# A change to a kernel

A Trainium2 kernel in Tile. Each change is traced through the code before it is run; then its result is given, and at the end why.

## The inputs

From the reference program:

~~~python
D_MODEL = 1024
BATCH = 1
SEQ = 1024
DEPTH = 2
GRID_W = 64
CTX_LEN = 256
D_FF = 4 * D_MODEL
EPS = 1e-6
N_EVEN = (DEPTH + 1) // 2
N_ODD = DEPTH // 2
MLSTM_HEADS = 6
MLSTM_DH = 128
D_A = MLSTM_HEADS * MLSTM_DH
D_B = D_MODEL - D_A
FNET_GROUPS = 4
FNET_GC = D_B // FNET_GROUPS
MLSTM_CHUNK = 64
QK_CONV_W = 3
EVEN_IN = 4 * D_A + 4 * MLSTM_HEADS + D_B
DIFF_HEADS = 6
DIFF_DH = 64
DIFF_DV = 2 * DIFF_DH
D_C = DIFF_HEADS * DIFF_DV
D_D = D_MODEL - D_C
CONV_W = 31
ODD_IN = 3 * D_C + 2 * D_D
Q_BLOCK = 128
ROPE_BASE = 10000.0
kernel_name = "hybrid_mlstm_fnet_diffattn_conformer_dit"
_first_inputs = setup_inputs
_narrow_inputs = setup_inputs
~~~

The reference program's inputs, by name, type and shape:

~~~text
x: float32 [1, 1024, 1024]
c: float32 [1, 1024]
ctx: float32 [1, 256, 1024]
c_ctx: float32 [1024]
w_mod: float32 [2, 1024, 6144]
b_mod: float32 [2, 6144]
g_norm: float32 [2, 2, 1024]
w_in_even: float32 [1, 1024, 3352]
b_gate: float32 [1, 24]
w_qk_conv: float32 [1, 3, 1536]
g_mlstm_head: float32 [1, 768]
w_out_even: float32 [1, 1024, 1024]
w_in_odd: float32 [1, 1024, 2816]
lam_p: float32 [1, 4, 64]
g_subln: float32 [1, 128]
w_dw: float32 [1, 31, 256]
g_conv_ln: float32 [1, 256]
b_conv_ln: float32 [1, 256]
w_out_odd: float32 [1, 1024, 1024]
w_ff1: float32 [2, 1024, 4096]
w_ff2: float32 [2, 4096, 1024]
g_final: float32 [1024]
~~~

## The kernel

This version passes the check below. Parts that the changes do not touch are left out, as marked.

~~~python
import math
from contextlib import ExitStack, nullcontext
import numpy as np
import concourse.bass as bass
from concourse import mybir
from concourse.masks import make_identity
F32 = mybir.dt.float32
F32R = mybir.dt.float32r
AF = mybir.ActivationFunctionType
ALU = mybir.AluOpType
PSUM = bass.MemoryType.PSUM
DRAM = bass.MemoryType.DRAM
ADD, SUB, MUL, MAX, MIN = ALU.add, ALU.subtract, ALU.mult, ALU.max, ALU.min
P = 128
D = 1024
KT = D // P
T_LAT, T_CTX = 1024, 256
NTOK = T_LAT + T_CTX
NCH = NTOK // P
EPS = 1e-6
TBS = [(0, 512), (512, 512), (1024, 256)]
HB = 3
V_C, V_CC, V_GN, V_BM, V_CONV, V_GH, V_GS, V_DW, V_LNG, V_LNB, V_GF = (
    0, 8, 16, 48, 144, 180, 186, 187, 249, 251, 253)
NVEC = 261
def body(tc, A, out):
    with ExitStack() as es:
        trunk(tc, es, A, out)
def flat(t):
    return t.rearrange("p a b c -> p (a b c)")
def trunk(tc, es, A, out):
    nc = tc.nc
    act, dve, pool, pe, sp = nc.scalar, nc.vector, nc.gpsimd, nc.tensor, nc.sync
    cst = es.enter_context(tc.tile_pool(name="cst", bufs=1))
    wp = es.enter_context(tc.tile_pool(name="wp", bufs=1))
    ap_ = es.enter_context(tc.tile_pool(name="acts", bufs=1))
    psa = es.enter_context(tc.tile_pool(name="psa", bufs=3, space=PSUM))
    psb_stack = es.enter_context(ExitStack())
    cur = {"psb": psb_stack.enter_context(tc.tile_pool(name="psb", bufs=4, space=PSUM))}
    dram = es.enter_context(tc.tile_pool(name="dram", bufs=1, space=DRAM))
    def f(ap):
        return ap.bitcast(F32)
    ident = cst.tile([P, P], F32, name="ident")
    make_identity(nc, ident)
    ones = cst.tile([P, P], F32, name="ones")
    nc.any.memset(ones, 1.0)
    oneD = cst.tile([P, 1], F32, name="oneD")
    nc.any.memset(oneD, 1.0 / D)
    vec = cst.tile([P, NVEC], F32, name="vec")
    sp.dma_start(vec, A["vec"])
    def col(i):
        return vec[:, i:i + 1]
    def acc(w=512):
        t = psa.tile([P, 512], F32, tag="acc", name="acc")
        return t[:, :w]
    def aux(name="aux"):
        return cur["psb"].tile([P, 512], F32, tag="aux", name=name)
    def lone():
        return cur["psb"].tile([P, 512], F32, tag="lone", bufs=1, name="lone")
    def wstage(src, shape):
        st = wp.tile([P, 1024], F32, tag="st", bufs=3, name="st")
        n = int(np.prod(shape))
        v = st[:, :n]
        if len(shape) == 2:
            v = v.rearrange("p (a b) -> p a b", b=shape[1])
        sp.dma_start(v, src)
        return v
    nsplit = [0]
    def wsplit(v, shape, pl=None, tag="wa", bufs=3):
        pl = pl or wp
        n = int(np.prod(shape))
        hi = pl.tile([P, 1024], F32R, tag=tag + "h", bufs=bufs, name=tag + "h")[:, :n]
        lo = pl.tile([P, 1024], F32R, tag=tag + "l", bufs=bufs, name=tag + "l")[:, :n]
        if len(shape) == 2:
            hi = hi.rearrange("p (a b) -> p a b", b=shape[1])
            lo = lo.rearrange("p (a b) -> p a b", b=shape[1])
        act.copy(hi, v)
        dve.tensor_sub(lo, v, f(hi))
        return hi, lo
    def wload(src, shape, pl=None, tag="wa", bufs=3):
        return wsplit(wstage(src, shape), shape, pl, tag, bufs)
    def actpair(tb, pl=None, pre="a", bufs=(32, 16)):
        pl = pl or ap_
        w = TBS[tb][1]
        t, b = (pre + "5", bufs[0]) if w == 512 else (pre + "2", bufs[1])
        hi = pl.tile([P, w], F32R, tag=t, bufs=b, name=t)
        lo = pl.tile([P, w], F32R, tag=t, bufs=b, name=t)
        return hi, lo
    def mm3(ps, lhs, rhs, first, last):
        (lh, ll), (rh, rl) = lhs, rhs
        pe.matmul(ps, lh, rh, start=first, stop=False)
        pe.matmul(ps, lh, rl, start=False, stop=False)
        pe.matmul(ps, ll, rh, start=False, stop=last)
    def proj(ps, w, h, order=range(KT)):
        for n, k in enumerate(order):
            mm3(ps, (w[0][:, k, :], w[1][:, k, :]), h[k], n == 0, n == KT - 1)
    sT = cst.tile([P, KT, 32], F32, name="sT")
    nc.any.memset(sT, 0.0)
    th = cst.tile([P, 16], F32, name="th")
    act.activation(th, vec[:, V_C:V_C + 16], AF.Tanh, scale=0.5)
    cs_ = cst.tile([P, 16], F32, name="cs_")
# ... lines 102 to 104 left out
    mod = cst.tile([P, 2, 6, 8, 2], F32, name="mod")
    def mod_steps(l, ch, st_fn, nt=8):
        ps = lone()
        for t0 in range(0, 8, nt):
            for k in range(KT):
                st = st_fn(A["w_mod"][l, k, :, ch, t0 * P:(t0 + nt) * P])
                v = st.rearrange("p (t j i) -> p t j i", j=4, i=32)
                for j in range(4):
                    pe.matmul(ps[32 * j:32 * j + 32, t0 * 32:(t0 + nt) * 32], sT[:, k, :], v[:, :, j, :],
                              start=(k == 0), stop=(k == KT - 1), tile_position=(0, 32 * j))
                if k < KT - 1 or t0 + nt < 8:
                    yield
        mt = cst.tile([P, 256], F32, tag="mt", bufs=1, name="mt")
        dve.transpose(mt, ps[:, 0:256])
        b = vec[:, V_BM + (l * 6 + ch) * 8:V_BM + (l * 6 + ch) * 8 + 8]
        for s in range(2):
            dve.tensor_add(mod[:, l, ch, :, s], mt[:, s:256:32], b)
        yield
    def mod_chunk(l, ch, st_fn):
        for _ in mod_steps(l, ch, st_fn):
            pass
    AB = cst.tile([P, 4, 8, 2], F32, name="AB")
    def mod_affine(l, n):
        g = vec[:, V_GN + (2 * l + n) * 8:V_GN + (2 * l + n) * 8 + 8]
        for s in range(2):
            dve.scalar_tensor_tensor(AB[:, 2 * l + n, :, s], mod[:, l, 3 * n + 1, :, s], 1.0, g, ADD, MUL)
    def sq_acc(tmp, x, k, tot):
        w = x.shape[-1]
        if k == 0:
            act.activation(tot[:, :w], x, AF.Square)
        else:
            s = tmp()
            act.activation(s[:, :w], x, AF.Square)
            dve.tensor_add(tot[:, :w], tot[:, :w], s[:, :w])
    nhalf = cst.tile([P, 4], F32, name="nhalf")
    nc.any.memset(nhalf, -0.5)
    def rstd_of(tot, w, scale_col, aux=aux):
        n = w // P
        pr = aux()
        for j in range(n):
            pe.matmul(pr[:, j:j + 1], tot[:, j * P:(j + 1) * P], scale_col, start=True, stop=True)
        r4 = cst.tile([P, 4], F32, tag="r4", bufs=2, name="r4")
        dve.tensor_scalar(r4[:, :n], pr[:, :n], EPS, None, ADD)
        q4 = cst.tile([P, 4], F32, tag="q4", bufs=2, name="q4")
        pool.tensor_tensor(q4[:, :n], r4[:, :n], nhalf[:, :n], ALU.pow)
        dg = cst.tile([P, 4, P], F32, tag="dg", bufs=1, name="dg")
        for j in range(n):
            dve.tensor_scalar(dg[:, j, :], ident, q4[:, j:j + 1], None, MUL)
        pe.matmul(pr[:, :w], ones, dg[:, :n, :], start=True, stop=True)
        return pr
    def norm_apply(tmp, x, r, l, n, k, s, tb):
        w = x.shape[-1]
        t = tmp()[:, :w]
        b = mod[:, l, 3 * n, k, s:s + 1]
        dve.scalar_tensor_tensor(t, x, AB[:, 2 * l + n, k, s:s + 1], r[:, :w], MUL, MUL)
        hi, lo = actpair(tb)
        act.activation(hi, t, AF.Identity, bias=b)
        dve.scalar_tensor_tensor(lo, t, b, f(hi), ADD, SUB)
        return hi, lo
    hT = {}
    with tc.tile_pool(name="start", bufs=1) as p0, tc.tile_pool(name="startw", bufs=1) as p0w:
        xs = {(k, tb): p0.tile([P, TBS[tb][1]], F32, name=f"x{k}_{tb}") for tb in (0, 1, 2) for k in range(KT)}
        def tmp():
            return p0.tile([P, 512], F32, tag="tmp", bufs=8, name="tmp")
        def st0(src):
            t = p0w.tile([P, 1024], F32, tag="wm", bufs=6, name="wm")
            sp.dma_start(t, src)
            return t
        def load_xs(tb):
            o, w = TBS[tb]
            for k in range(KT):
                sp.dma_start(xs[k, tb], A["xT"][:, k, o:o + w])
        load_xs(0)
        mod_chunk(0, 1, st0)
        wgf = [wload(A["w_gf"][:, a:b, :], (b - a, 280)) for a, b in ((0, 3), (3, 6), (6, 8))]
        mod_chunk(0, 0, st0)
        load_xs(1)
        load_xs(2)
        mod_affine(0, 0)
        for tb in (0, 1, 2):
            o, w = TBS[tb]
            tot = p0.tile([P, 512], F32, tag="tot", bufs=2, name="tot")
            for k in range(KT):
                sq_acc(tmp, xs[k, tb], k, tot)
            r = rstd_of(tot, w, oneD)
            for k in range(KT):
                hT[k, tb] = norm_apply(tmp, xs[k, tb], r, 0, 0, k, 1 if tb == 2 else 0, tb)
    rb = dram.tile([3, NCH, 2, 2, 2, P], F32, name="rb")
    dc = dram.tile([12, NCH], F32, name="dc")
    hraw = dram.tile([6, P, NTOK], F32, name="hraw")
    og = dram.tile([6, P, NTOK], F32, name="og")
    yf = dram.tile([2, P, NTOK], F32, name="yf")
    csw = cst.tile([P, 3, NCH, 12], F32, name="csw")
    decb = cst.tile([P, 12, NCH], F32, name="decb")
    cwh = cst.tile([P, 36], F32, name="cwh")
    dve.tensor_scalar(cwh, vec[:, V_CONV:V_CONV + 36], 0.5, None, MUL)
    ghh = cst.tile([P, 6], F32, name="ghh")
    dve.tensor_scalar(ghh, vec[:, V_GH:V_GH + 6], 0.5, None, MUL)
    def tok(c):
        tb, off = (c // 4, c % 4 * P) if c < 8 else (2, (c - 8) * P)
        return tb, off
    QS = P ** -0.5
    with ExitStack() as em, ExitStack() as eg:
        pm = em.enter_context(tc.tile_pool(name="mixa", bufs=1, reuse_waits="tile"))
        pf4 = eg.enter_context(tc.tile_pool(name="four", bufs=1, side="right", reuse_waits="tile"))
        pg = eg.enter_context(tc.tile_pool(name="gate", bufs=1, reuse_waits="tile"))
        G = pf4.tile([P, NCH, 24], F32, name="G")
        chd = pg.tile([P, 2, P], F32, name="chd")
        sp.dma_start(chd, A["chd"])
        bg = pf4.tile([P, 24], F32, name="bg")
        sp.dma_start(bg, A["b_gate"].partition_broadcast(P))
        fh = pf4.tile([P, NCH, 256], F32R, name="fh")
        fl = pf4.tile([P, NCH, 256], F32R, name="fl")
        for c in range(NCH):
            tb, off = tok(c)
            ps = acc(280)
# ... lines 221 to 228 left out
        LI = pg.tile([P, NCH, 64], F32, name="LI")
        LF = pg.tile([P, NCH, 64], F32, name="LF")
# ... lines 231 to 236 left out
        def g12(name):
            return pg.tile([P, NCH, 2, 6], F32, name=name)
# ... lines 239 to 252 left out
        def rows(name):
            return pg.tile([64, NTOK], F32, name=name)
        RI, RF, M, F_ = rows("RI"), rows("RF"), rows("M"), rows("F_")
        for src, dst in ((LI, RI), (LF, RF)):
# ... lines 257 to 262 left out
        def rv(t, a, b):
            return t[32:64, b - 1::-1] if a == 0 else t[32:64, b - 1:a - 1:-1]
        def scan(o, d0, d1, init, op0, op1):
            dve.tensor_tensor_scan(o, d0, d1, init, op0, op1)
# ... lines 267 to 274 left out
        mn, mp, fl_, dcy = (pg.tile([64, NCH], F32, name=n) for n in ("mn", "mp", "fl_", "dcy"))
# ... lines 276 to 286 left out
        dve.tensor_sub(fl_, fl_, mn)
        def ch(t):
            return t.rearrange("p (c t) -> p c t", t=P)
        def columns(q, src):
            for c0 in (0, 8):
                n = min(8, NCH - c0)
                ps = aux("pst")
                for c in range(c0, c0 + n):
                    pe.transpose(ps[:, (c - c0) * 64:(c - c0 + 1) * 64], src[:, c * P:(c + 1) * P],
                                 ident[0:64, 0:64])
                v = ps[:, :n * 64].rearrange("p (c d x) -> p c d x", d=2, x=32)
                dve.tensor_copy(csw[:, q, c0:c0 + n, :].rearrange("p c (d x) -> p c d x", d=2),
                                v[:, :, :, 0:6])
        def to_rb(kind, t):
            for d in range(2):
                for g in range(3):
                    a = 32 * d + 2 * g
                    sp.dma_start(rb[g, :, kind, d].rearrange("c h t -> h c t"), ch(t)[a:a + 2])
# ... lines 305 to 313 left out
        for q, src in ((2, M), (0, RI), (1, RF)):
# ... lines 315 to 318 left out
        def qk_tile(dst, h, hh, wcol):
            w = wload(A["w_qk0"][wcol], (KT, P))
            u = pm.tile([P, NTOK + 4], F32, tag="u", bufs=1, name="u")
# ... lines 322 to 328 left out
            for tb, (o, n) in enumerate(TBS):
                b = o if tb < 2 else o + 2
                y = pm.tile([P, 512], F32, tag="cy", bufs=2, name="cy")[:, :n]
                t = pm.tile([P, 512], F32, tag="ct", bufs=2, name="ct")[:, :n]
# ... lines 333 to 338 left out
        def qk_proj(g, which):
            t = {}
            for tb, (o, n) in enumerate(TBS):
                tg, b = ("qk5", 6) if n == 512 else ("qk2", 3)
                t[tb] = pm.tile([P, 2, n], F32, tag=tg, bufs=b, name=tg)
            for hh in range(2):
                qk_tile(t, 2 * g + hh, hh, 6 * which + 2 * g + hh)
            return t
        k0 = qk_proj(0, 1)
# ... lines 348 to 355 left out
        def chan(zs, W, o0):
            n = W // 2
            for m in range(2):
                z0, y1 = (pm.tile([P, 512], F32, tag="ct", bufs=2, name="ct") for _ in range(2))
                z1, y0 = (pm.tile([P, 512], F32, tag="cy", bufs=2, name="cy") for _ in range(2))
# ... lines 361 to 376 left out
        for m in range(2):
            for k in range(2):
                mm3(zc[m][:, :256], (fh[:, 8 + k, m * P:(m + 1) * P], fl[:, 8 + k, m * P:(m + 1) * P]),
                    (th_[:, k, :], tl_[:, k, :]), k == 0, k == 1)
        chan([(z[:, 0:P], z[:, P:256]) for z in zc], T_CTX, T_LAT)
        eg.close()
        pb = em.enter_context(tc.tile_pool(name="mixb", bufs=1, reuse_waits="tile"))
        def v_proj0(g):
            v = {}
            wv = [wload(A["w_v0"][g][:, a:a + 4, :], (4, 256)) for a in (0, 4)]
            for c in (9, 8, 7, 6, 5, 4, 3, 2, 1, 0):
                tb, off = tok(c)
                ps = acc(256)
                for kk in range(KT):
                    w = wv[kk // 4]
                    mm3(ps, tuple(t[:, off:off + P] for t in hT[kk, tb]),
                        (w[0][:, kk % 4, :], w[1][:, kk % 4, :]), kk == 0, kk == KT - 1)
                v[c] = pb.tile([P, 2, P + 1], F32, tag="v", bufs=13, name="v")
                nc.any.memset(v[c][:, :, P:P + 1], 1.0)
                act.copy(v[c][:, :, 0:P], ps.rearrange("p (h d) -> p h d", d=P))
            return v
        def pv3(t):
            return t[:, 0:2 * (P + 1)].rearrange("p (h d) -> p h d", d=P + 1)
        def stm(src):
            t = pb.tile([P, 512], F32, tag="stm", bufs=2, name="stm")
            sp.dma_start(t, src)
            return t
        def all_mods():
            for l, c in [(0, 2), (0, 4), (0, 3), (0, 5)] + [(1, c) for c in (1, 0, 2, 4, 3, 5)]:
                yield from mod_steps(l, c, stm, 4)
        mods = all_mods()
        def mods_on(n):
            for _ in range(n):
                next(mods, None)
        def st_update(g, c, d, k, v, old):
            tb, off = tok(c)
            pk = aux("pk")
            kw = pb.tile([P, 2, P], F32, tag="kw", bufs=2, name="kw")
            for hh in range(2):
                pe.transpose(pk[:, hh * P:(hh + 1) * P], k[tb][:, hh, off:off + P], ident)
            for hh in range(2):
                j = 6 * d + 2 * g + hh
                act.activation(kw[:, hh, :], pk[:, hh * P:(hh + 1) * P], AF.Copy, scale=csw[:, 1, c, j:j + 1])
            pu = aux("pu")
            for hh in range(2):
                pe.matmul(pv3(pu)[:, hh, :], kw[:, hh, :], v[c][:, hh, :], start=True, stop=True)
            new = pb.tile([P, 2, P + 1], F32, tag="c" + "fb"[d], bufs=(3, 10)[d], name="c" + "fb"[d])
            if old is None:
                act.copy(new, pv3(pu))
            else:
                for hh in range(2):
                    j = 6 * d + 2 * g + hh
                    dve.scalar_tensor_tensor(new[:, hh, :], old[:, hh, :], decb[:, j, c:c + 1], pv3(pu)[:, hh, :],
                                             MUL, ADD)
            return new
        def mlstm(g, q, k, v):
# ... lines 433 to 441 left out
            for c in order_f:
                tb, off = tok(c)
                bc = pb.tile([P, 2, 2, 2, P], F32, tag="bc", bufs=2, name="bc")
                sp.dma_start(bc, rb[g, c].partition_broadcast(P))
                E = pb.tile([P, 2, 2, P], F32, tag="E", bufs=2, name="E")
# ... lines 447 to 458 left out
                qs = pb.tile([P, 2, 2, P], F32, tag="qs", bufs=2, name="qs")
# ... lines 460 to 475 left out
                dd = pb.tile([P, 2, 2], F32, tag="dd", bufs=2, name="dd")
# ... lines 477 to 480 left out
                ht = pb.tile([P, 2, P], F32, tag="ht", bufs=2, name="ht")
                jk = pb.tile([P, P], F32, tag="jk", bufs=1, name="jk")
                ss = pb.tile([P, 2], F32, tag="ss", bufs=2, name="ss")
# ... lines 484 to 489 left out
                rs = pb.tile([P, 2], F32, tag="rs", bufs=2, name="rs")
                pool.tensor_tensor(rs, ss, nhalf[:, 0:2], ALU.pow)
                ph = aux("ph")
                ho = pb.tile([P, 2, P], F32, tag="ho", bufs=2, name="ho")
                for hh in range(2):
                    dve.tensor_scalar(ht[:, hh, :], ht[:, hh, :], rs[:, hh:hh + 1], None, MUL)
                    pe.transpose(ph[:, hh * P:(hh + 1) * P], ht[:, hh, :], ident)
                    act.activation(ho[:, hh, :], ph[:, hh * P:(hh + 1) * P], AF.Copy,
                                   scale=ghh[:, 2 * g + hh:2 * g + hh + 1])
                mods_on(3)
                sp.dma_start(hraw[2 * g:2 * g + 2, :, c * P:(c + 1) * P].rearrange("h p t -> p h t"), ho)
        def o_tile(w, h, tb):
            o, n = TBS[tb]
            ps = acc(n)
            proj(ps, w, [hT[k, tb] for k in range(KT)])
            t = pm.tile([P, 512], F32, tag="ct", bufs=2, name="ct")[:, :n]
            act.activation(t, ps, AF.Tanh, scale=0.5)
            sp.dma_start(og[h, :, o:o + n], t)
        qk = (q0, k0)
        for g in range(3):
            v = v_proj0(g)
            mlstm(g, *qk, v)
            if g < 2:
                k0 = qk_proj(g + 1, 1)
                qk = (qk_proj(g + 1, 0), k0)
        mods_on(160)
        mod_affine(0, 1)
        mod_affine(1, 0)
        mod_affine(1, 1)
        for h in range(3):
            w = wload(A["w_o0"][h], (KT, P))
            for tb in (0, 1, 2):
                o_tile(w, h, tb)
        wo = [wload(A["w_o0"][h], (KT, P)) for h in (3, 4, 5)]
        for tb in (0, 1, 2):
            for h in (3, 4, 5):
                o_tile(wo[h - 3], h, tb)
    def strm(tb):
        return 1 if tb == 2 else 0
    class Res:
        def __init__(self, l, tmp):
            self.l, self.tmp, self.x, self.tot, self.bank = l, tmp, {}, {}, lone
        def update(self, ps, ch, fo, tb, norm, seg=None):
            xt, s = self.x[fo, tb], strm(tb)
            if seg:
                xt = xt[:, seg[1]:seg[1] + seg[2]]
            with tc.high_priority():
                dve.scalar_tensor_tensor(xt, ps, mod[:, self.l, ch, fo, s:s + 1], xt, MUL, ADD)
            if norm:
                key = seg or tb
                if fo == 0:
                    self.tot[key] = self.tmp()
                with tc.high_priority() if seg else nullcontext():
                    sq_acc(self.tmp, xt, fo, self.tot[key])
        def out_mm(self, w, cat, fo, tb, order):
            ps = acc(TBS[tb][1])
            proj(ps, w, [cat[k, tb] for k in range(KT)], order)
            self.update(ps, 2, fo, tb, True)
        def norm2(self, tb):
            r = rstd_of(self.tot[tb], TBS[tb][1], oneD, self.bank)
            return lambda: {(k, tb): norm_apply(self.tmp, self.x[k, tb], r, self.l, 1, k, strm(tb), tb) for k in range(KT)}
    def mlp(res, pf, pw, p2, tbs, h2, segs, finish, pre, lead):
        l = res.l
        nh = A["ff1"].shape[1]
        first = nh % HB or HB
        blocks = [list(range(first))] + [list(range(b, b + HB)) for b in range(first, nh, HB)]
        def load(hd, w1, w2):
            if hd not in w1:
                w1[hd] = wload(A["ff1"][l, hd], (KT, P))
            if hd not in w2:
                w2[hd] = wload(A["ff2"][l, hd], (1024,), pw, "wb")
        def up(w1, tb):
            n = TBS[tb][1]
            ps = acc(n)
            proj(ps, w1, [h2[k, tb] for k in range(KT)])
            r = pf.tile([P, 512], F32, tag="s5", bufs=13, name="s5")[:, :n]
            act.activation(r, ps, AF.Relu)
            act.activation(r, r, AF.Square)
            hi, lo = actpair(tb, p2 if tb == 2 else pf, "s", (13, 6))
            act.copy(hi, r)
            dve.tensor_sub(lo, r, f(hi))
            return hi, lo
        def down(blk, w2, s, fo, seg, norm):
            tb, a, n = seg
            ps = aux("ff2")[:, :n]
            for j, hd in enumerate(blk):
                mm3(ps, tuple(t[:, fo * P:(fo + 1) * P] for t in w2[hd]), tuple(t[:, a:a + n] for t in s[hd, tb]),
                    j == 0, j == len(blk) - 1)
            res.update(ps, 5, fo, tb, norm, seg if norm else None)
        def ups(blk, w1, w2, s, tb):
            for hd in blk:
                load(hd, w1, w2)
                s[hd, tb] = up(w1[hd], tb)
        torder = list(dict.fromkeys(g[0] for g in segs))
        w1, w2, s = {}, {}, {}
        for i, tb in enumerate(torder):
            for bi, blk in enumerate(blocks[:lead]):
                if lead > 1:
                    w1, w2, s = {}, {}, {}
                ups(blk, w1, w2, s, tb)
                if bi == 0 and i + 1 < len(torder):
                    pre[torder[i + 1]]()
                for fo in range(KT):
                    down(blk, w2, s, fo, (tb, 0, TBS[tb][1]), False)
        for blk in blocks[lead:-1]:
            w1, w2, s = {}, {}, {}
            for hd in blk:
                load(hd, w1, w2)
                for tb in tbs:
                    s[hd, tb] = up(w1[hd], tb)
            for fo in range(KT):
                for tb in tbs:
                    down(blk, w2, s, fo, (tb, 0, TBS[tb][1]), False)
        blk, late = blocks[-1], []
        w1, w2, s = {}, {}, {}
        two = len(torder) == 2
        ups(blk, w1, w2, s, torder[0])
        for i, tb in enumerate(torder):
            if i + 1 < len(torder):
                ups(blk[:1] if two else blk, w1, w2, s, torder[i + 1])
            elif two:
                ups(blk[1:], w1, w2, s, tb)
            for fn in late:
                fn()
            late = []
            for seg in segs:
                if seg[0] == tb:
                    for fo in range(KT):
                        down(blk, w2, s, fo, seg, True)
                        if fo == 3:
                            for fn in late:
                                fn()
                            late = []
                    late = [finish(seg, rstd_of(res.tot[seg], seg[2], oneD, acc if two and seg == segs[-1] else lone))]
        for fn in late:
            fn()
    def split_act(t, tb):
        hi, lo = actpair(tb)
        act.copy(hi, t)
        dve.tensor_sub(lo, t, f(hi))
        return hi, lo
    def cat0(k, tb):
        o, w = TBS[tb]
        st = wp.tile([P, 1024], F32, tag="st", bufs=3, name="st")
        a = st[:, :w]
        if k < 6:
            b = st[:, 512:512 + w]
            sp.dma_start(a, hraw[k, :, o:o + w])
            sp.dma_start(b, og[k, :, o:o + w])
            dve.scalar_tensor_tensor(a, b, 1.0, a, ADD, MUL)
        else:
            sp.dma_start(a, yf[k - 6, :, o:o + w])
        return split_act(a, tb)
    xd = dram.tile([P, KT, T_LAT], F32, name="xd")
    h1 = {}
    with ExitStack() as ef:
        pfw, pfx, pf, pfy = (ef.enter_context(tc.tile_pool(name=n, bufs=1, reuse_waits="tile"))
                             for n in ("ffw0", "ffx0", "ff0", "ffy0"))
        def tmp():
            return pf.tile([P, 512], F32, tag="s5", bufs=13, name="s5")
        res = Res(0, tmp)
        cat = {}
        order = (6, 7, 0, 1, 2, 3, 4, 5)
        ws = [wload(A["w_out0"][fo], (KT, P)) for fo in range(2)]
        for tb in (0, 1, 2):
            for k in order:
                cat[k, tb] = cat0(k, tb)
        for tb in (0, 1, 2):
            o, w = TBS[tb]
            for k in range(KT):
                tg, b = ("x5", 8) if tb < 2 else ("x2", 4)
                res.x[k, tb] = (pfx if tb == 1 or tb == 2 and k < 4 else pfy).tile([P, w], F32, tag=tg, bufs=b, name=tg)
        for fo in range(5):
            w = ws[fo] if fo < 2 else wload(A["w_out0"][fo], (KT, P))
            for tb in (0, 1, 2):
                o, n = TBS[tb]
                for k in range(fo * 2, min(8, fo * 2 + 2)):
                    sp.dma_start(res.x[k, tb], A["xT"][:, k, o:o + n])
                res.out_mm(w, cat, fo, tb, order)
        wl = [wload(A["w_out0"][fo], (KT, P), pfw, "wb") for fo in range(5, 8)]
        h2, late = {}, {}
        for tb in (0, 2, 1):
            for fo in range(5, 8):
                res.out_mm(wl[fo - 5], cat, fo, tb, order)
            if tb == 2:
                h2.update(late[0]())
            late[tb] = res.norm2(tb)
        pre = {tb: lambda tb=tb: h2.update(late[tb]()) for tb in (1, 2)}
        def fin0(seg, r):
            tb, o, w = seg[0], *TBS[seg[0]]
            def apply():
                for k in range(KT):
                    if tb < 2:
                        sp.dma_start(xd[:, k, o:o + w], res.x[k, tb])
                    h1[k, tb] = norm_apply(tmp, res.x[k, tb], r, 1, 0, k, strm(tb), tb)
            return apply
        mlp(res, pf, pfw, pfy, (0, 1, 2), h2, [(tb, 0, TBS[tb][1]) for tb in (0, 2, 1)], fin0, pre, 1)
    lam_init = 0.8 - 0.6 * math.exp(-0.3 * 1)
    ha = dram.tile([6, P, T_LAT], F32, name="ha")
    yd = dram.tile([2, P, T_LAT], F32, name="yd")
    qd = dram.tile([3, 4, 2, 2, 32, T_LAT], F32R, name="qd")
    kd = dram.tile([3, 4, 2, 2, 32, NTOK], F32R, name="kd")
    e1, er = ExitStack(), ExitStack()
    pv = e1.enter_context(tc.tile_pool(name="val1", bufs=1, reuse_waits="tile"))
    pm = e1.enter_context(tc.tile_pool(name="mix1", bufs=1, reuse_waits="tile"))
    pc = er.enter_context(tc.tile_pool(name="proj1", bufs=1, side="right", reuse_waits="tile"))
    psb_stack.close()
    psb2 = e1.enter_context(tc.tile_pool(name="psb2", bufs=2, space=PSUM, reuse_waits="tile"))
    cur["psb"] = psb2
    pss = e1.enter_context(tc.tile_pool(name="pss", bufs=3, space=PSUM, reuse_waits="tile"))
    dwh = pv.tile([P, 62], F32, name="dwh")
    dve.tensor_scalar(dwh, vec[:, V_DW:V_DW + 62], 0.5, None, MUL)
    lnh = pv.tile([P, 4], F32, name="lnh")
    dve.tensor_scalar(lnh, vec[:, V_LNG:V_LNG + 4], 0.5, None, MUL)
    gsl = pv.tile([P, 1], F32, name="gsl")
    dve.tensor_scalar(gsl, col(V_GS), 1.0 - lam_init, None, MUL)
    one256 = pv.tile([P, P], F32, name="one256")
    nc.any.memset(one256, 1.0 / 256)
    lp = pv.tile([P, 4, 64], F32, name="lp")
    sp.dma_start(lp, A["lam_p"].partition_broadcast(P))
    lq = pv.tile([P, 2, 64], F32, name="lq")
    dve.tensor_mul(lq[:, 0, :], lp[:, 0, :], lp[:, 1, :])
    dve.tensor_mul(lq[:, 1, :], lp[:, 2, :], lp[:, 3, :])
    ls = pv.tile([P, 2], F32, name="ls")
    dve.tensor_reduce(ls, lq, mybir.AxisListType.X, ADD)
    act.activation(ls, ls, AF.Exp)
    nlam = pv.tile([P, 1], F32, name="nlam")
    dve.tensor_sub(nlam, ls[:, 1:2], ls[:, 0:1])
    dve.tensor_scalar(nlam, nlam, -lam_init, None, ADD)
    def hk(tb):
        return [h1[k, tb] for k in range(KT)]
    z = []
    def glu(m):
        wg = wload(A["w_glu"][2 + m], (KT, P))
        wa = wload(A["w_glu"][m], (KT, P))
        u = pc.tile([P, T_LAT + 30], F32, tag="uz", bufs=3, name="uz")
        nc.any.memset(u[:, 0:15], 0.0)
        nc.any.memset(u[:, T_LAT + 15:], 0.0)
        for tb in (0, 1):
            o = TBS[tb][0]
            pg_, pa_ = acc(), acc()
            proj(pg_, wg, hk(tb))
            t = pc.tile([P, 512], F32, tag="rt", bufs=3, name="rt")
            act.activation(t, pg_, AF.Tanh, scale=0.5)
            proj(pa_, wa, hk(tb))
            dve.scalar_tensor_tensor(u[:, 15 + o:15 + o + 512], t, 1.0, pa_, ADD, MUL)
        return u
    def conv(m, u):
        zm = pc.tile([P, T_LAT + 30], F32, tag="uz", bufs=3, name="uz")[:, 0:T_LAT]
        dve.tensor_scalar(zm, u[:, 0:T_LAT], dwh[:, m:m + 1], None, MUL)
        for j in range(1, 31):
            dve.scalar_tensor_tensor(zm, u[:, j:j + T_LAT], dwh[:, 2 * j + m:2 * j + m + 1], zm, MUL, ADD)
        z.append(zm)
    def layernorm_silu():
        for tb in (0, 1):
            o = TBS[tb][0]
            pmn = acc()
            for m in range(2):
                pe.matmul(pmn, one256, z[m][:, o:o + 512], start=(m == 0), stop=(m == 1))
            zt = pc.tile([P, 512], F32, tag="rt", bufs=3, name="rt")
            tq = pc.tile([P, 512], F32, tag="rt", bufs=3, name="rt")
            for m in range(2):
                dve.tensor_sub(z[m][:, o:o + 512], z[m][:, o:o + 512], pmn)
                act.activation(tq if m else zt, z[m][:, o:o + 512], AF.Square)
            dve.tensor_add(zt, zt, tq)
            r = rstd_of(zt, 512, one256[:, 0:1], acc)
            for m in range(2):
                v = z[m][:, o:o + 512]
                dve.tensor_mul(v, v, r)
                act.activation(v, v, AF.Identity, scale=lnh[:, m:m + 1], bias=lnh[:, 2 + m:3 + m])
                t = pc.tile([P, 512], F32, tag="rt", bufs=3, name="rt")
                act.activation(t, v, AF.Tanh)
                dve.scalar_tensor_tensor(v, t, 1.0, v, ADD, MUL)
                sp.dma_start(yd[m, :, o:o + 512], v)
    def to_stack(dst, g, half, t, o, n, sc):
        hi = pc.tile([P, 512], F32R, tag="rh", bufs=2, name="rh")[:, :n]
        lo = pc.tile([P, 512], F32R, tag="rh", bufs=2, name="rh")[:, :n]
        act.activation(hi, t, AF.Copy, scale=sc)
        dve.scalar_tensor_tensor(lo, t, sc, f(hi), MUL, SUB)
        for kind, s in ((0, hi), (1, lo)):
            sp.dma_start(f(dst[g, :, kind, half, :, o:o + n]), f(s))
    def rope_proj(g, q):
        w = [wload(A["w_qk1"][q, g, half], (KT, P)) for half in range(2)]
        dst, sc = (kd, 1.0) if q else (qd, 0.125)
        for tb in ((0, 1, 2) if q else (0, 1)):
            o, n = TBS[tb]
            pA, pB = acc(n), acc(n)
            proj(pA, w[0], hk(tb))
            proj(pB, w[1], hk(tb))
            t = [pc.tile([P, 512], F32, tag="rt", bufs=3, name="rt")[:, :n] for _ in range(3 if tb < 2 else 2)]
            if tb == 2:
                act.copy(t[0], pA)
                act.copy(t[1], pB)
                to_stack(dst, g, 0, t[0], o, n, sc)
                to_stack(dst, g, 1, t[1], o, n, sc)
                continue
            c_, s_ = (pc.tile([P, 512], F32, tag=x, bufs=1, name=x) for x in ("rc", "rs"))
            sp.dma_start(c_, A["rope"][0, :, o:o + n])
            sp.dma_start(s_, A["rope"][1, :, o:o + n])
            dve.tensor_mul(t[0], pA, c_)
            dve.tensor_mul(t[1], pB, s_)
            dve.tensor_sub(t[2], t[0], t[1])
            dve.tensor_mul(t[0], pA, s_)
            dve.tensor_mul(t[1], pB, c_)
            to_stack(dst, g, 0, t[2], o, n, sc)
            dve.tensor_add(t[0], t[0], t[1])
            to_stack(dst, g, 1, t[0], o, n, sc)
    def v_proj(g):
        wv = [wload(A["w_v1"][g][:, a:a + 4, :], (4, 256)) for a in (0, 4)]
        v = {}
        for c in (0, 1, 2, 3, 8, 9, 4, 5, 6, 7):
            tb, off = tok(c)
            ps = acc(256)
            for kk in range(KT):
                w = wv[kk // 4]
                mm3(ps, tuple(t[:, off:off + P] for t in h1[kk, tb]),
                    (w[0][:, kk % 4, :], w[1][:, kk % 4, :]), kk == 0, kk == KT - 1)
            vt = pv.tile([P, 256], F32, tag="v", bufs=13, name="v")
            act.copy(vt, ps)
            v[c] = vt
        return v
    SEG = ((0, 512), (512, 512), (1024, 256))
    AX = mybir.AxisListType.X
    def attention(g, v, tb_major):
        K, Q = {}, {}
        its = [(0, 0), (1, 0), (1, 1), (0, 1)] if tb_major else [(hh, tb) for hh in (0, 1) for tb in (0, 1)]
        for hh, tb in its:
            o = TBS[tb][0]
            for m in range(2):
                if (hh, m) not in K:
                    K.pop((1 - hh, m), None)
                    K[hh, m] = pm.tile([P, NTOK], F32R, tag="K", bufs=3, name="K")
                    sp.dma_start(f(K[hh, m]), f(kd[g, 2 * hh + m].rearrange("a b i t -> (a b i) t")))
                Q[m] = pm.tile([P, 2, 512], F32R, tag="Q", bufs=3, name="Q")
                for kind in range(2):
                    src = qd[g, 2 * hh + m, kind].rearrange("b i t -> (b i) t")[:, o:o + 512]
                    for dup in range(2):
                        sp.dma_start(f(Q[m][64 * dup:64 * dup + 64, kind, :]), f(src))
            for qb in range(4):
                p = []
                Z = pt.tile([P, 2, 3], F32, tag="Z", bufs=3, name="Z")
                for m in range(2):
                    S, mx = [], pt.tile([P, 3], F32, tag="mx", bufs=3, name="mx")
                    for i, (a, n) in enumerate(SEG):
                        s_ = acc(n) if tb_major and tb == 0 and m else pss.tile([P, 512], F32, tag="S", name="S")[:, :n]
                        for kind in range(2):
                            pe.matmul(s_, Q[m][:, kind, qb * P:(qb + 1) * P], K[hh, m][:, a:a + n],
                                      start=(kind == 0), stop=(kind == 1))
                        dve.tensor_reduce(mx[:, i:i + 1], s_, AX, MAX)
                        S.append(s_)
                    nm = pt.tile([P, 1], F32, tag="nm", bufs=3, name="nm")
                    dve.tensor_reduce(nm, mx, AX, MAX, negate=True)
                    e = pt.tile([P, NTOK], F32, tag=f"p{m}", bufs=2, name=f"p{m}")
                    for i, (a, n) in enumerate(SEG):
                        act.activation(e[:, a:a + n], S[i], AF.Exp, bias=nm, accum_out=Z[:, m, i:i + 1])
                    p.append(e)
                zs = pt.tile([P, 4], F32, tag="zs", bufs=3, name="zs")
                dve.tensor_reduce(zs[:, 0:2], Z, AX, ADD)
                dve.reciprocal(zs[:, 2:4], zs[:, 0:2])
                c1 = pt.tile([P, 1], F32, tag="c1", bufs=2, name="c1")
# ... lines 850 to 852 left out
                for c0 in (0, 4, 8):
                    n = min(4, NCH - c0)
                    pT = aux("pT")
                    for c in range(c0, c0 + n):
                        pe.transpose(pT[:, (c - c0) * P:(c - c0 + 1) * P], p[0][:, c * P:(c + 1) * P], ident)
                    aT = pt.tile([P, 512], F32, tag="aT", bufs=3, name="aT")
                    act.copy(aT[:, :n * P], pT[:, :n * P])
                    po = aux("po") if po is None else po
                    for c in range(c0, c0 + n):
                        pe.matmul(po[:, 0:P], aT[:, (c - c0) * P:(c - c0 + 1) * P], v[c][:, hh * P:(hh + 1) * P],
                                  start=(c == 0), stop=(c == NCH - 1))
                ob = pt.tile([P, P], F32, tag="ob", bufs=2, name="ob")
                ss = pt.tile([P, 2], F32, tag="ss", bufs=2, name="ss")
# ... lines 866 to 869 left out
                act.activation(ob, po[:, 0:P], AF.Copy, scale=ss[:, 1:2])
                pe.transpose(po[:, P:2 * P], ob, ident)
                oo = pt.tile([P, P], F32, tag="oo", bufs=2, name="oo")
                act.activation(oo, po[:, P:2 * P], AF.Copy, scale=gsl)
                t0 = o + qb * P
                sp.dma_start(ha[2 * g + hh, :, t0:t0 + P], oo)
    pt = e1.enter_context(tc.tile_pool(name="att", bufs=1, reuse_waits="tile"))
    def qk_proj1(g):
        rope_proj(g, 1)
        rope_proj(g, 0)
    v = v_proj(0)
    u = [glu(0)]
    qk_proj1(0)
    conv(0, u[0])
    attention(0, v, False)
    u.append(glu(1))
    qk_proj1(1)
    v = v_proj(1)
    conv(1, u[1])
    attention(1, v, False)
    layernorm_silu()
    qk_proj1(2)
    v = v_proj(2)
    er.close()
    attention(2, v, True)
    def cat1(k, tb):
        o, w = TBS[tb]
        a = wp.tile([P, 1024], F32, tag="st", bufs=3, name="st")[:, :w]
        sp.dma_start(a, (ha[k] if k < 6 else yd[k - 6])[:, o:o + w])
        return split_act(a, tb)
    px = es.enter_context(tc.tile_pool(name="x0", bufs=1, side="right", reuse_waits="tile"))
    order = (6, 7, 0, 1, 2, 3, 4, 5)
    res = Res(1, lambda: px.tile([P, 512], F32, tag="t", bufs=5, name="t"))
    cat, h2 = {}, {}
    def load_x(pl, tb):
        o, w = TBS[tb]
        for k in range(KT):
            res.x[k, tb] = pl.tile([P, w], F32, tag="x", bufs=8, name="x")
            sp.dma_start(res.x[k, tb], xd[:, k, o:o + w])
    def out_rows(tb):
        for k in order:
            cat[k, tb] = cat1(k, tb)
        for fo in range(KT):
            res.out_mm(wload(A["w_out1"][fo], (KT, P)), cat, fo, tb, order)
        h2.update(res.norm2(tb)())
    res.bank = aux
    load_x(px, 0)
    out_rows(0)
    e1.close()
    psb3 = es.enter_context(tc.tile_pool(name="psb3", bufs=4, space=PSUM, reuse_waits="tile"))
    cur["psb"] = psb3
    res.bank = lone
    pfw, pfx, pf = (es.enter_context(tc.tile_pool(name=n, bufs=1, reuse_waits="tile")) for n in ("ffw1", "ffx1", "ff1"))
    load_x(pfx, 1)
    def fin1(seg, r):
        tb, a, n = seg
        o = TBS[tb][0] + a
        def apply():
            for k in range(KT):
                t = res.x[k, tb][:, a:a + n]
                dve.scalar_tensor_tensor(t, t, col(V_GF + k), r[:, :n], MUL, MUL)
                sp.dma_start(out[:, k, o:o + n], t)
        return apply
    mlp(res, pf, pfw, None, (0, 1), h2, [(0, 0, 512), (1, 0, 256), (1, 256, 256)], fin1, {1: lambda: out_rows(1)}, 2)
def fourier_tables():
    def pos(T):
        t, k = np.arange(T)[:, None], np.arange(T // 2)[None, :]
        ang = 2 * np.pi * ((t * k) % T) / T
        c, s = np.cos(ang), np.sin(ang)
        s[:, 0] = 1.0 - 2.0 * (np.arange(T) % 2)
        return (np.concatenate([c, s], axis=1) / np.sqrt(T)).astype(np.float32)
    j = np.arange(64)
    ang = 2 * np.pi * (np.outer(j, j) % 64) / 64
    chd = np.zeros((P, 2, P), np.float32)
    for q, m in enumerate((np.cos(ang), np.sin(ang))):
        chd[0:64, q, 0:64] = chd[64:, q, 64:] = (m / 8.0).astype(np.float32)
    return pos(T_LAT).reshape(8, P, 1024), pos(T_CTX).reshape(2, P, 256).transpose(1, 0, 2), chd
def rope_tables():
    t = np.arange(T_LAT)
    inv = np.float32(10000.0) ** (-np.arange(16, dtype=np.float32) / np.float32(16))
    ang = np.concatenate([(t // 64).astype(np.float32)[:, None] * inv, (t % 64).astype(np.float32)[:, None] * inv], 1)
    ang = np.tile(ang.T, (4, 1))
    return np.stack([np.cos(ang), np.sin(ang)]).astype(np.float32)
def layout(inputs):
# ... lines 954 to 957 left out
    cols = [i["c"][0], i["c_ctx"], i["g_norm"], i["b_mod"], i["w_qk_conv"][0], i["g_mlstm_head"][0],
            i["g_subln"][0], i["w_dw"][0], i["g_conv_ln"][0], i["b_conv_ln"][0], i["g_final"]]
    a["vec"] = np.concatenate([v.reshape(-1, P) for v in cols], axis=0).T
    we = i["w_in_even"][0]
    def cols128(w):
        return w.reshape(KT, P, -1, P).transpose(2, 1, 0, 3)
    a["w_qk0"] = cols128(we[:, 0:1536])
    a["w_v0"] = we[:, 1536:2304].reshape(KT, P, 3, 256).transpose(2, 1, 0, 3)
    a["w_o0"] = cols128(we[:, 2304:3072])
    a["w_gf"] = we[:, 3072:3352].reshape(KT, P, 280).transpose(1, 0, 2)
    a["b_gate"] = i["b_gate"][0]
    a["tabl"], a["tabc"], a["chd"] = fourier_tables()
    a["w_out0"], a["w_out1"] = cols128(i["w_out_even"][0]), cols128(i["w_out_odd"][0])
    wo = i["w_in_odd"][0]
    a["w_glu"] = cols128(wo[:, 2304:2816])
    a["w_v1"] = wo[:, 1536:2304].reshape(KT, P, 3, 256).transpose(2, 1, 0, 3)
    a["w_qk1"] = wo[:, 0:1536].reshape(KT, P, 2, 3, 4, 2, 32).transpose(2, 3, 5, 1, 0, 4, 6)
    a["lam_p"] = i["lam_p"][0]
    a["rope"] = rope_tables()
    a["ff1"] = np.stack([cols128(i["w_ff1"][l]) for l in range(2)])
    a["ff2"] = i["w_ff2"].reshape(2, -1, P, D)
    a["w_mod"] = i["w_mod"].reshape(2, KT, P, 6, D)
    return {k: np.ascontiguousarray(v) for k, v in a.items()}
def kernel(**inputs):
    import concourse.bacc as bacc
    import concourse.tile as tile
    from concourse.bass_utils import run_bass_kernel_spmd
    nc = bacc.Bacc("TRN2", target_bir_lowering=False, num_devices=1, dynamic_dma_scratch_size=1024)
    arrays, A = {}, {}
    for n, v in layout(inputs).items():
        arrays[f"in_{n}_dram"] = v
        A[n] = nc.dram_tensor(f"in_{n}_dram", v.shape, mybir.dt.from_np(v.dtype), kind="ExternalInput").ap()
    out = nc.dram_tensor("out_0_dram", (P, KT, T_LAT), F32, kind="ExternalOutput").ap()
# ... lines 991 to 996 left out
~~~

## The check

Each version is built for the chip and then run in the instruction-level simulator with its race detector on. The run must end, and the outputs must be finite and agree with the reference within bounds. A version can fail by a data race, a semaphore race, a deadlock, NaN or inf, wrong values, a read of memory that it has not written, or a refusal by the build. The simulator fills memory that was never written with NaN and refuses most reads of bytes that still belong to an earlier tile. Tile gives a tile its slot at its first write; tiles of one tag take their slots in the order in which the code first writes them, while other ready work may be reordered; a deadlock over slots is found when the kernel is built.

## Change 1, to the kernel above

~~~diff
--- before.py
+++ after.py
@@ -123,10 +123,38 @@
     def mod_chunk(l, ch, st_fn):
         for _ in mod_steps(l, ch, st_fn):
             pass
+    one1 = cst.tile([P, 33], F32, name="one1")
+    nc.any.memset(one1, 0.0)
+    nc.any.memset(one1[:, 1:2], 1.0)
+    def mod_steps_dve(l, ch, ns):
+        b0 = V_BM + (l * 6 + ch) * 8
+        for q in range(4):
+            av = [cst.tile([P, 360], F32, tag="csw", name="av0")[:, 0:256],
+                  cst.tile([P, 256], F32, tag="mt", name="av1")][:ns]
+            for k0 in (0, 4):
+                w = wstage(A["w_mod"][l, k0:k0 + 4, :, ch, q * 256:(q + 1) * 256].rearrange("k p c -> p k c"), (4, 256))
+                for k in range(k0, k0 + 4):
+                    for s in range(ns):
+                        if k == 0:
+                            dve.tensor_scalar(av[s], w[:, 0, :], sT[:, 0, s:s + 1], None, MUL)
+                        else:
+                            dve.scalar_tensor_tensor(av[s], w[:, k - k0, :], sT[:, k, s:s + 1], av[s], MUL, ADD)
+                    yield
+            ps = lone()
+            for s in range(ns):
+                v = av[s].rearrange("p (t j i) -> p t j i", j=4, i=32)
+                for j in range(4):
+                    pe.matmul(ps[32 * j:32 * j + 32, 0:64], one1[:, 1 - s:33 - s], v[:, :, j, :], start=(s == 0),
+                              stop=(s == ns - 1), tile_position=(0, 32 * j))
+            mt = cst.tile([P, 4, P], F32, tag="dg", name="mq")[:, 0, 0:64]
+            dve.transpose(mt, ps[:, 0:64])
+            for s in range(ns):
+                dve.tensor_add(mod[:, l, ch, 2 * q:2 * q + 2, s], mt[:, s:64:32], vec[:, b0 + 2 * q:b0 + 2 * q + 2])
+            yield
     AB = cst.tile([P, 4, 8, 2], F32, name="AB")
-    def mod_affine(l, n):
+    def mod_affine(l, n, ns=2):
         g = vec[:, V_GN + (2 * l + n) * 8:V_GN + (2 * l + n) * 8 + 8]
-        for s in range(2):
+        for s in range(ns):
             dve.scalar_tensor_tensor(AB[:, 2 * l + n, :, s], mod[:, l, 3 * n + 1, :, s], 1.0, g, ADD, MUL)
     def sq_acc(tmp, x, k, tot):
         w = x.shape[-1]
@@ -194,7 +222,7 @@
     hraw = dram.tile([6, P, NTOK], F32, name="hraw")
     og = dram.tile([6, P, NTOK], F32, name="og")
     yf = dram.tile([2, P, NTOK], F32, name="yf")
-    csw = cst.tile([P, 3, NCH, 12], F32, name="csw")
+    csw = cst.tile([P, 3 * NCH * 12], F32, tag="csw", name="csw").rearrange("p (a b c) -> p a b c", b=NCH, c=12)
     decb = cst.tile([P, 12, NCH], F32, name="decb")
     cwh = cst.tile([P, 36], F32, name="cwh")
     dve.tensor_scalar(cwh, vec[:, V_CONV:V_CONV + 36], 0.5, None, MUL)
@@ -402,7 +430,7 @@
             sp.dma_start(t, src)
             return t
         def all_mods():
-            for l, c in [(0, 2), (0, 4), (0, 3), (0, 5)] + [(1, c) for c in (1, 0, 2, 4, 3, 5)]:
+            for l, c in ((0, 2), (0, 4), (0, 3), (0, 5)):
                 yield from mod_steps(l, c, stm, 4)
         mods = all_mods()
         def mods_on(n):
@@ -514,8 +542,6 @@
                 qk = (qk_proj(g + 1, 0), k0)
         mods_on(160)
         mod_affine(0, 1)
-        mod_affine(1, 0)
-        mod_affine(1, 1)
         for h in range(3):
             w = wload(A["w_o0"][h], (KT, P))
             for tb in (0, 1, 2):
@@ -548,7 +574,7 @@
         def norm2(self, tb):
             r = rstd_of(self.tot[tb], TBS[tb][1], oneD, self.bank)
             return lambda: {(k, tb): norm_apply(self.tmp, self.x[k, tb], r, self.l, 1, k, strm(tb), tb) for k in range(KT)}
-    def mlp(res, pf, pw, p2, tbs, h2, segs, finish, pre, lead):
+    def mlp(res, pf, pw, p2, tbs, h2, segs, finish, pre, lead, side):
         l = res.l
         nh = A["ff1"].shape[1]
         first = nh % HB or HB
@@ -562,10 +588,10 @@
             n = TBS[tb][1]
             ps = acc(n)
             proj(ps, w1, [h2[k, tb] for k in range(KT)])
-            r = pf.tile([P, 512], F32, tag="s5", bufs=13, name="s5")[:, :n]
+            r = pf.tile([P, 512], F32, tag="s5", bufs=11, name="s5")[:, :n]
             act.activation(r, ps, AF.Relu)
             act.activation(r, r, AF.Square)
-            hi, lo = actpair(tb, p2 if tb == 2 else pf, "s", (13, 6))
+            hi, lo = actpair(tb, p2 if tb == 2 else pf, "s", (11, 6))
             act.copy(hi, r)
             dve.tensor_sub(lo, r, f(hi))
             return hi, lo
@@ -598,8 +624,12 @@
                 for tb in tbs:
                     s[hd, tb] = up(w1[hd], tb)
             for fo in range(KT):
+                for _ in range(3):
+                    next(side, None)
                 for tb in tbs:
                     down(blk, w2, s, fo, (tb, 0, TBS[tb][1]), False)
+        for _ in side:
+            pass
         blk, late = blocks[-1], []
         w1, w2, s = {}, {}, {}
         two = len(torder) == 2
@@ -646,7 +676,7 @@
         pfw, pfx, pf, pfy = (ef.enter_context(tc.tile_pool(name=n, bufs=1, reuse_waits="tile"))
                              for n in ("ffw0", "ffx0", "ff0", "ffy0"))
         def tmp():
-            return pf.tile([P, 512], F32, tag="s5", bufs=13, name="s5")
+            return pf.tile([P, 512], F32, tag="s5", bufs=11, name="s5")
         res = Res(0, tmp)
         cat = {}
         order = (6, 7, 0, 1, 2, 3, 4, 5)
@@ -683,7 +713,13 @@
                         sp.dma_start(xd[:, k, o:o + w], res.x[k, tb])
                     h1[k, tb] = norm_apply(tmp, res.x[k, tb], r, 1, 0, k, strm(tb), tb)
             return apply
-        mlp(res, pf, pfw, pfy, (0, 1, 2), h2, [(tb, 0, TBS[tb][1]) for tb in (0, 2, 1)], fin0, pre, 1)
+        def mods1():
+            for c in (1, 0, 2, 4, 3, 5):
+                yield from mod_steps_dve(1, c, 2 if c < 2 else 1)
+            mod_affine(1, 0)
+            mod_affine(1, 1, 1)
+        mlp(res, pf, pfw, pfy, (0, 1, 2), h2, [(tb, 0, TBS[tb][1]) for tb in (0, 2, 1)], fin0, pre, 1,
+            mods1())
     lam_init = 0.8 - 0.6 * math.exp(-0.3 * 1)
     ha = dram.tile([6, P, T_LAT], F32, name="ha")
     yd = dram.tile([2, P, T_LAT], F32, name="yd")
@@ -930,7 +966,7 @@
                 dve.scalar_tensor_tensor(t, t, col(V_GF + k), r[:, :n], MUL, MUL)
                 sp.dma_start(out[:, k, o:o + n], t)
         return apply
-    mlp(res, pf, pfw, None, (0, 1), h2, [(0, 0, 512), (1, 0, 256), (1, 256, 256)], fin1, {1: lambda: out_rows(1)}, 2)
+    mlp(res, pf, pfw, None, (0, 1), h2, [(0, 0, 512), (1, 0, 256), (1, 256, 256)], fin1, {1: lambda: out_rows(1)}, 2, iter(()))
 def fourier_tables():
     def pos(T):
         t, k = np.arange(T)[:, None], np.arange(T // 2)[None, :]
~~~

### Trace

1. The hunks, in order.
 - (a) Adds `one1` [P,33] in `cst` and `mod_steps_dve`. The latter touches `st` slots in `wp`, tags `csw`, `mt`, `dg` in `cst`, and the `lone` bank. `mod_affine` gains `ns`.
 - (b) `csw` becomes a flat [P,360] tile, tag `csw`, viewed 4-D.
 - (c) `all_mods` keeps only the four layer-0 chunks.
 - (d) The two layer-1 `mod_affine` calls leave the mixer phase.
 - (e) `mlp` gains `side`.
 - (f) Tag `s5` goes from 13 to 11 slots in `up`, for `r` and for the pair.
 - (g) The middle block loop advances `side` three times per `fo`, then drains it.
 - (h) `tmp` of layer 0 takes `s5` with 11.
 - (i) `mods1` is passed to the layer-0 call, and `iter(())` to the layer-1 call.

2. Arithmetic of `mod_steps_dve`. For s=0, `one1[:, 1:33]` has its 1 in column 0; for s=1, `one1[:, 0:32]` has it in column 1. So row 32j+s of `ps` gets the sum over partitions of `av[s]`, at column t*32+i. `v[:, :, j, :]` is [P,2,32], which makes 64 columns. The transpose in 32x32 blocks puts that at partition 32j+i, column t*32+s, and `mt[:, s:64:32]` takes t=0,1 into `mod[..., 2q:2q+2, s]`. At q=3 the source columns are 768..1023 and the target tiles 6,7. The values match the old scheme.

3. PSUM flags there. Is a partial sum lost, since `start=(s == 0)` is raised four times in one bank? Each j writes its own 32-partition quadrant, and the Trainium skill (PSUM) states that the clear covers the bank times the quadrants written. The s=1 matmuls then add. All four tiles use the full 128 rows, so no two row tiles share the bank. Closed.

4. Unwritten `mod` entries. Chunks 2..5 of layer 1 fill only s=0. Readers with l=1: `fin0` uses chunk 0 and `AB[:, 2]` (from chunk 1) for both streams, and both chunks have ns=2. `Res(1)` handles tb 0 and 1 only, so s=0. `mod_affine(1, 1, 1)` reads s=0. Every read has a writer.

5. Step count of `side`. Each q yields 4+4+1=9, each chunk 36, six chunks 216. `nh`=32, first block 2 heads, then 10 blocks of 3. With `lead`=1, `blocks[1:-1]` has 9 blocks, each 8*3=24 steps: 216. The drain runs the two `mod_affine` calls, ahead of the `finish` calls that read `AB`. The old generator now yields 4*16=64, and `mods_on(160)` exhausts it.

6. `st` held over a block border. After 24 steps the generator stands six yields into q=2, with k=6,7 of that `w` unread, and the next block asks for six `st` tiles out of three slots. Do they hang on each other? The unread operations need only `w`, `sT` and `av[s]`, all present, so the scheduler can place them before the blocked load. At 48 steps only k=3 is pending, likewise ready; at 72 nothing is. This is no cycle.

7. Tags `csw`, `mt`, `dg`, `lone`. Readers of the original `csw` in printed code are in `st_update`; `mlstm` is partly left out, and it is called before the MLP. `mt` is last used by the old generator, drained earlier. No `rstd_of` comes between the `side` steps. The deferred `norm2` results in `lone` are consumed by `pre[2]` and `pre[1]` in the lead loop. For ns=1, `av1` is created and never written, so it claims no slot.

8. Now `s5` at 11. Tiles of `up`: `r`, then for tb 0 and 1 also `hi` and `lo` from `actpair(..., "s", (11, 6))`, all of tag `s5` in `pf`. For tb 2 the pair goes to `s2` in `pfy` and only `r` is in `s5`. The middle loop runs `for hd in blk:` and `for tb in tbs: s[hd, tb] = up(...)` for the whole block before any `down`. With three heads that makes 3*2*2=12 live `hi`/`lo` tiles, plus one `r`: 13, the old constant exactly.

9. First middle block, heads 2,3,4, with 11 slots and earlier tiles released.
 - Head 2: tb0 pair, tb1 pair: 4 held, each `r` returned.
 - Head 3: 8 held.
 - Head 4, tb0: 10 held.
 - Head 4, tb1: `r` takes slot 11.
 - `act.copy(hi, r)` needs a twelfth. `r` cannot go back before `hi` and `lo` have been written from it.

10. Can reordered `down` work free slots? The six tb0 tiles are complete, so tb0 sums are computable, but those tiles are released only after `fo`=7. `ps = aux("ff2")` has tag `aux`, 4 slots, first written in code order: (fo0,tb0), (fo0,tb1), (fo0,tb2), (fo1,tb0) and so on.
 - (fo0,tb0) finishes and returns its bank.
 - (fo0,tb1) can run j=0,1 but needs `s[4,1]` for j=2, so it keeps a bank.
 - (fo0,tb2) needs `s[4,2]`, whose `r` comes after the blocked `hi` in tag `s5`; it keeps a bank too.
 - (fo1,tb0) finishes; (fo1,tb1) and (fo1,tb2) take the remaining banks.

 All four `aux` slots are then held, so (fo2,tb0) cannot start. The tb0 tiles still owe reads for `fo`=2..7, and the tb1 tiles wait for `s[4,1]` itself. If those sums are not started early, nothing is released either. Nothing returns an `s5` slot under any order.

11. Could another tile of the tag return a slot? Lead-block tiles and `tmp` tiles are earlier and were already counted as returned; `down` here has `norm=False`, so `sq_acc` plays no part. `side` uses `st`, `cst` tags and `lone`, none of them `s5`. The layer-1 call has the same need, tbs (0,1): 12 pairs' tiles plus `r` against 11.

12. Space. The cut gives back 2*2048=4096 bytes while `one1` adds 132 bytes, 160 with padding, in `cst`; the full total cannot be formed from the printed parts. It does not affect the slot count.

13. Weighing. The modulation rewrite holds in values, flags and initialisation. The slot cycle in the first middle block of the layer-0 MLP does not depend on timing: 12 tiles must be live with `r` beside them and 11 slots exist. The forecast is a deadlock over slots, found when the kernel is built.

Verdict before the run: it deadlocks (chance of passing: 4 in 100).

### Result

The version deadlocked.

~~~text
DeadlockException: Deadlock detected!
Tile s5_8527 (needed by I-8529, InstTensorCopy from kernel.py::595) is waiting for a slot of tag 's5' (without tag= or offset=, a tile's tag is its name) of pool 'ff0' (bufs=11); all of that tag's slots are held by s5_8279, s5_8280, s5_8311, s5_8312, s5_8387, s5_8388, s5_8419, s5_8420, s5_8495, s5_8496, s5_8524.
Tile ff2_8664 (needed by I-8665, InstMatmult from kernel.py::91) is waiting for a slot of tag 'aux' of pool 'psb' (bufs=4); all of that tag's slots are held by ff2_8584, ff2_8595, ff2_8625, ff2_8636.
Tile wbh_8923 (needed by I-8925, InstTensorCopy from kernel.py::77) is waiting for a slot of tag 'wbh' (without tag= or offset=, a tile's tag is its name) of pool 'ffw0' (bufs=3); all of that tag's slots are held by wbh_8247, wbh_8355, wbh_8463.
Tile acc_8991 (needed by I-8992, InstMatmult from kernel.py::91) is waiting for a slot of tag 'acc' (without tag= or offset=, a tile's tag is its name) of pool 'psa' (bufs=3); all of that tag's slots are held by acc_8531, acc_8927, acc_8959.
Tile st_9291 (needed by I-9292, InstDMACopy from kernel.py::66) is waiting for a slot of tag 'st' (without tag= or offset=, a tile's tag is its name) of pool 'wp' (bufs=3); all of that tag's slots are held by st_8921, st_9029, st_9137.
If the tiles on a line above must be live at the same time, raise bufs= for their tag or give some of them another tag.
  line 1027, in kernel: with tile.TileContext(nc) as tc:
~~~

## Trying a fix

Steps 8 to 10 found this fault: s5_8527 is the twelfth tile, the eleven holders include s5_8524 as `r`, and four ff2 tiles fill `aux`. A repair must supply 13 `s5` slots, at all three printed counts; 12 would still stop `lo`.

~~~diff
--- before.py
+++ after.py
@@ -589,8 +589,8 @@
             ps = acc(n)
             proj(ps, w1, [h2[k, tb] for k in range(KT)])
-            r = pf.tile([P, 512], F32, tag="s5", bufs=11, name="s5")[:, :n]
+            r = pf.tile([P, 512], F32, tag="s5", bufs=13, name="s5")[:, :n]
             act.activation(r, ps, AF.Relu)
             act.activation(r, r, AF.Square)
-            hi, lo = actpair(tb, p2 if tb == 2 else pf, "s", (11, 6))
+            hi, lo = actpair(tb, p2 if tb == 2 else pf, "s", (13, 6))
             act.copy(hi, r)
             dve.tensor_sub(lo, r, f(hi))
@@ -677,5 +677,5 @@
                              for n in ("ffw0", "ffx0", "ff0", "ffy0"))
         def tmp():
-            return pf.tile([P, 512], F32, tag="s5", bufs=11, name="s5")
+            return pf.tile([P, 512], F32, tag="s5", bufs=13, name="s5")
         res = Res(0, tmp)
         cat = {}
~~~

Twelve pair tiles and one `r` now fit, so the block reaches its `down` calls and the other waits clear. The 4096 bytes return while `one1` stays; the printed tiles of the layer-0 MLP sum to about 226.9 thousand bytes per partition, under 229376 less the 1024 of scratch, though left-out lines could add some. The `st` tile held over a block border was hidden until now, but its pending reads are ready. A pass is likely. Chance of passing: 84 in 100.

The patched version passed the check.

The run confirms that 13 slots let the build order every block, and that the version as a whole fits its memory and agrees with the reference; it was not run on a chip. The patch cures the fault for the check. It gives up only the saving of two `s5` slots and keeps the modulation rewrite. The counts in `up` and `tmp` were restored together. The plan's claim that a repair must supply 13 `s5` slots is too strict: the message also names another tag as a way out, and with `r` under a tag of its own the pair tiles of a block would need 12 `s5` slots; that was not run. The layer-1 call takes its `s5` pool through `up` too, so it is mended as well.

## Why change 1 failed

The rule, that a tile keeps its slot until its last reader is done, follows from the message and the middle loop of `mlp`: a tag needs as many slots as the loop holds live before a consumer can release one. Before the change `s5` had 13 slots, exactly the 12 pair tiles and the last `r`, with none to spare.

On a chip. The build stops while the instructions are being ordered, so no program exists and nothing reaches a chip.

The trace in hindsight. Steps 8 to 10 decided it, and they hold.

The failed build stopped before any values were computed. The pass of the patched version bears out the outcome of steps 2 to 7 as a whole, not each of them alone. It also settles the space that step 12 left open: with the two slots back and `one1` added, the version still fits.

Step 7 rested partly on `mlstm`, whose lines are partly left out. Step 11's layer-1 need, also 12 plus `r`, was not reached by the failing build; the patched version has 13 there too through `up`.

To carry over. When `bufs` of a tag is cut, count the tiles of that tag that a loop keeps live before its first consumer can release any, including the temporary still being read while the last pair is written.
